# A change to a kernel

A Trainium2 kernel in Tile. Each change is traced through the code before it is run; then its result is given, and at the end why.

## The inputs

From the reference program:

~~~python
D_MODEL = 1024
BATCH = 1
SEQ = 1024
DEPTH = 2
DEC_BATCH = 8
DEC_SEQ = 1
PAST_LEN = 2048
PAGE_SIZE = 128
F32 = jnp.float32
EPS = 1e-6
N_EVEN = (DEPTH + 1) // 2
N_ODD = DEPTH // 2
GDN_HEADS = 4
GDN_DK = 128
GDN_DV = 128
GDN_CONV = 4
GDN_CHUNK = 64
GDN_QKV = GDN_HEADS * (2 * GDN_DK + GDN_DV)
SWA_GROUPS = ((128, 1), (512, 4), (2048, 16))
N_SWA_GROUPS = 3
SWA_HEADS = 4
SWA_HD = 128
SWA_GW = SWA_HEADS * SWA_HD
LRU_WIDTH = D_MODEL
LRU_BLOCKS = 4
LRU_BW = LRU_WIDTH // LRU_BLOCKS
LRU_CONV = 4
LRU_C = 8.0
MEM_LEN = 256
MEM_HEADS = 4
MEM_HD = 128
MEM_W = MEM_HEADS * MEM_HD
EVEN_SIZES = (GDN_QKV, GDN_HEADS * GDN_DV, GDN_HEADS, GDN_HEADS,
              3 * N_SWA_GROUPS * SWA_GW, SWA_GW, MEM_W, MEM_W)
EVEN_IN = sum(EVEN_SIZES)
EVEN_MIX = GDN_HEADS * GDN_DV + SWA_GW + MEM_W
ODD_SIZES = (LRU_WIDTH, LRU_WIDTH, MEM_W, MEM_W)
ODD_IN = sum(ODD_SIZES)
ODD_MIX = LRU_WIDTH + MEM_W
kernel_name = 'hybrid_gdn_dilated_rglru_mem_decoder_step'
~~~

The reference program's inputs, by name, type and shape:

~~~text
x_prompt: float32 [1, 1024, 1024]
x_sample: float32 [8, 1, 1024]
state_gdn: float32 [1, 8, 4, 128, 128]
state_gdn_conv: float32 [1, 8, 3, 1536]
cache_swa1: float32 [1, 8, 128, 2, 4, 128]
cache_swa2: float32 [1, 8, 512, 2, 4, 128]
cache_swa3: float32 [1, 8, 2048, 2, 4, 128]
state_lru: float32 [1, 8, 1024]
state_lru_conv: float32 [1, 8, 3, 1024]
cache_mem: float32 [2, 8, 256, 2, 4, 128]
mem_prompt: float32 [1, 256, 1024]
norm_pre: float32 [2, 1024]
norm_post: float32 [2, 1024]
mem_norm: float32 [2, 1024]
w_mem_kv: float32 [2, 1024, 1024]
w_in_even: float32 [1, 1024, 8200]
w_out_even: float32 [1, 1536, 1024]
gdn_conv_w: float32 [1, 4, 1536]
gdn_a_log: float32 [1, 4]
gdn_dt_bias: float32 [1, 4]
gdn_norm: float32 [1, 128]
w_in_odd: float32 [1, 1024, 3072]
w_out_odd: float32 [1, 1536, 1024]
lru_conv_w: float32 [1, 4, 1024]
lru_conv_b: float32 [1, 1024]
lru_wa: float32 [1, 4, 256, 256]
lru_ba: float32 [1, 4, 256]
lru_wx: float32 [1, 4, 256, 256]
lru_bx: float32 [1, 4, 256]
lru_lambda: float32 [1, 1024]
~~~

## The kernel

This version passes the check below. Parts that the changes do not touch are left out, as marked.

~~~python
from contextlib import ExitStack
import numpy as np
import concourse.bass as bass
from concourse import mybir
F32 = mybir.dt.float32
F32R = mybir.dt.float32r
I32 = mybir.dt.int32
AF = mybir.ActivationFunctionType
ALU = mybir.AluOpType
AX = mybir.AxisListType
PSUM = bass.MemoryType.PSUM
DRAM = bass.MemoryType.DRAM
P = 128
NT = 1032
CH = ((0, 352), (352, 336), (688, 344))
CW = 352
SC = 128.0 ** -0.5
EPS = 1e-6
NEG = -1.0e30
DIL = (1, 4, 16)
LEN = (128, 512, 2048)
def _offsets(spec):
    o, d = 0, {}
    for n, w in spec:
        d[n] = (o, w)
        o += w
    return d, o
CST, NCST = _offsets((("ident", 128), ("ones", 128), ("upper", 128),
                      ("smask", 256), ("gmask", 128), ("lev1", 128), ("lev2", 128),
                      ("selb", 8), ("newm", 1), ("rep32", 32)))
VEC, NVEC = _offsets((("npre", 16), ("npost", 16), ("nmem", 16), ("gnorm", 1), ("gconv", 48),
# ... lines 32 to 35 left out
    def put(n, a):
        o, w = CST[n]
        c[:, o:o + w] = a
# ... lines 39 to 51 left out
def body(ctx, tc, I, O):
    nc = tc.nc
    V, S, G, T = nc.vector, nc.scalar, nc.gpsimd, nc.tensor
    cst = ctx.enter_context(tc.tile_pool(name="cst", bufs=1))
    wp = ctx.enter_context(tc.tile_pool(name="wp", bufs=3))
    dr = ctx.enter_context(tc.tile_pool(name="dr", bufs=1, space=DRAM))
    pp = ctx.enter_context(tc.tile_pool(name="pp", bufs=3, space=PSUM))
    banks = {}
    def split_banks(na, nc_):
        if "es" in banks:
            banks["es"].close()
        es = banks["es"] = ExitStack()
        banks["a"] = es.enter_context(tc.tile_pool(name="pa", bufs=na, space=PSUM, reuse_waits="tile"))
        banks["c"] = es.enter_context(tc.tile_pool(name="pc", bufs=nc_, space=PSUM, reuse_waits="tile"))
    split_banks(2, 3)
    ctx.callback(lambda: banks["es"].close())
    cs = cst.tile([P, NCST], F32, name="cs")
    vec = cst.tile([P, NVEC], F32, name="vec")
    nc.scalar.dma_start(out=cs, in_=I["cst"])
    nc.scalar.dma_start(out=vec, in_=I["vecs"])
    def C(n):
        o, w = CST[n]
        return cs[:, o:o + w]
    def vc(n, i=0, w=1):
        o = VEC[n][0]
        return vec[:, o + i:o + i + w]
    ident, ones, upper = C("ident"), C("ones"), C("upper")
    def ptile(name):
        return banks["a"].tile([P, 512], F32, name=name, tag="a")
    def ctile(name):
        return banks["c"].tile([P, 512], F32, name=name, tag="c")
    def pool(stack, name, side="left"):
        return stack.enter_context(tc.tile_pool(name=name, bufs=1, side=side, reuse_waits="tile"))
    def rsqrt(y, x, t):
        yi = y.bitcast(I32)
        V.tensor_scalar(yi, x.bitcast(I32), 1, None, op0=ALU.logical_shift_right)
        V.tensor_scalar(yi, yi, -1.0, float(0x5F3759DF), op0=ALU.mult, op1=ALU.add)
        for _ in range(3):
            V.tensor_tensor(t, y, y, ALU.mult)
            V.scalar_tensor_tensor(t, t, -0.5, x, ALU.mult, ALU.mult)
            V.scalar_tensor_tensor(y, t, 1.5, y, ALU.add, ALU.mult)
# ... lines 93 to 106 left out
    def load_w(aps, name):
        res = []
        for n, ap in enumerate(aps):
            nk = ap.shape[1]
            w = wp.tile([P, NT], F32, name=f"{name}f{n}", tag="w")[:, :1024].rearrange("p (k c) -> p k c", k=8)
            hi = wp.tile([P, 8, P], F32R, name=f"{name}h{n}", tag="wh")
            lo = wp.tile([P, 8, P], F32R, name=f"{name}l{n}", tag="wl")
            ins = nc.sync.dma_start(out=w[:, :nk], in_=ap)
            loads[0] += 1
            if bulk and loads[0] > 12:
                with tc.issue_after(ins.ins):
                    o, a = bulk.pop()
# ... lines 119 to 123 left out
    def mm3(ps, w, x):
        last = len(w) - 1
        for k, ((wh, wl), (xh, xl)) in enumerate(zip(w, x)):
            T.matmul(ps, wh, xh, start=k == 0, stop=False)
            T.matmul(ps, wh, xl, start=False, stop=False)
            T.matmul(ps, wl, xh, start=False, stop=k == last)
    def proj(aps, x, name, drain, chunks=(0, 1, 2)):
        w = load_w(aps, name)
        for ci in chunks:
            c0 = CH[ci][0]
            n = x[ci][0][0].shape[1]
            ps = pp.tile([P, 512], F32, name=f"{name}p{ci}", tag="pp")
            mm3(ps[:, :n], w, x[ci])
            drain(ci, c0, n, ps[:, :n])
    def tok_rstd(pool, sqs, n, scale, name):
        nb = -(-n // P)
        cols = ctile(f"{name}c")
        x, y, t = (pool.tile([P, 3], F32, name=f"{name}{i}", tag=f"tr{i}", bufs=2) for i in "xyt")
# ... lines 142 to 151 left out
        for b in range(nb):
            o, w = b * P, min(P, n - b * P)
            dg = pool.tile([P, P], F32, name=f"{name}d{b}", tag="dg", bufs=2)
# ... lines 155 to 157 left out
    def chan_rstd(pool, xc, n, name):
        sqs = []
        for k in range(8):
            sq = pool.tile([P, CW], F32, name=f"{name}sq{k}", tag=f"sq{k % 2}", bufs=1 if k % 2 else 4)
            S.activation(sq[:, :n], xc[k], AF.Square)
            if k % 2:
                V.tensor_tensor(sqs[-1][:, :n], sqs[-1][:, :n], sq[:, :n], ALU.add)
            else:
                sqs.append(sq)
        return tok_rstd(pool, sqs, n, 1.0 / 1024.0, name)
    def norm_split(pool, xc, n, gname, gi, rs, outs, name, hb=2):
        for k in range(8):
            hf = pool.tile([P, CW], F32, name=f"{name}hf{k}", tag="hf", bufs=hb)
            V.scalar_tensor_tensor(hf[:, :n], xc[k], vc(gname, gi * 8 + k), rs, ALU.mult, ALU.mult)
            hi, lo = outs[k]
            S.copy(hi, hf[:, :n])
            (V if k % 2 else G).tensor_tensor(lo, hf[:, :n], hi, ALU.subtract)
    kts, vts = {}, {}
    x1d = dr.tile([P, 8, NT], F32, name="x1d")
    mixd = {l: dr.tile([P, 12, 1024], F32, name=f"mixd{l}") for l in range(2)}
    def new_h(pool, l):
        return [[(pool.tile([P, n], F32R, name=f"h{l}h{ci}{k}")[:, :], pool.tile([P, n], F32R, name=f"h{l}l{ci}{k}")[:, :])
                 for k in range(8)] for ci, (_, n) in enumerate(CH)]
    def mem_pair(pool, name):
        mh = pool.tile([P, 8, 256], F32R, name=f"mh{name}")
        ml = pool.tile([P, 8, 256], F32R, name=f"ml{name}")
        return mh, ml, [[(mh[:, k, :], ml[:, k, :]) for k in range(8)]]
    memd = dr.tile([P, 8, 256], F32, name="memd")
    def mem_norm(pool):
        xm = pool.tile([P, 8, 256], F32, name="xm", tag="xm")
# ... lines 188 to 193 left out
        rk = pool.tile([P, 256], F32, name="mrk")
        V.tensor_copy(rk, rs)
        def late():
            for k in range(8):
                V.scalar_tensor_tensor(xk[k], xk[k], vc("nmem", 8 + k), rk, ALU.mult, ALU.mult)
            nc.scalar.dma_start(out=memd, in_=xm)
        return o0, late
    def mem_reload(pool):
        mh, ml, o = mem_pair(pool, "r")
        for i in range(2):
            mf = wp.tile([P, NT], F32, name=f"mrl{i}", tag="w")[:, :1024].rearrange("p (k t) -> p k t", k=4)
            nc.sync.dma_start(out=mf, in_=memd[:, i * 4:i * 4 + 4])
            S.copy(mh[:, i * 4:i * 4 + 4], mf)
            V.tensor_tensor(ml[:, i * 4:i * 4 + 4], mf, mh[:, i * 4:i * 4 + 4], ALU.subtract)
        return o
    def mem_kv(l, outs, pool, part=None):
        if part != 1:
            kts[l] = cst.tile([P, 4, 256], F32, name=f"kt{l}", tag="kt", bufs=1)
            vts[l] = cst.tile([P, 2, 4, P], F32, name=f"vt{l}", tag="vt", bufs=1)
        kt, vt = kts[l], vts[l]
        for h in range(4 if part != 1 else 0):
            def dk(ci, c0, n, ps, h=h):
                S.copy(kt[:, h, :], ps)
# ... lines 217 to 219 left out
        for h in range(4 if part != 0 else 0):
            vf = pool.tile([P, 256], F32, name=f"vf{l}{h}", tag="vf", bufs=2)
            def dv(ci, c0, n, ps, vf=vf):
                S.copy(vf, ps)
# ... lines 224 to 229 left out
    def silu_drain(pool, dst, dst_s, name):
        def f(ci, c0, n, ps):
            th = pool.tile([P, CW], F32, name=f"{name}t{ci}", tag="th", bufs=2)
            S.activation(th[:, :n], ps, AF.Tanh, scale=0.5)
            npr = min(n, 1024 - c0)
            V.scalar_tensor_tensor(dst[:, c0:c0 + npr], th[:, :npr], 1.0, ps[:, :npr], ALU.add, ALU.mult)
            if npr < n:
                V.scalar_tensor_tensor(dst_s, th[:, npr:n], 1.0, ps[:, npr:n], ALU.add, ALU.mult)
        return f
    def mem_attend(pool, l, h, q, gate, mix):
        kt, vt = kts[l], vts[l]
        nm = pool.tile([P, 8], F32, name=f"nm{l}{h}", tag="nm", bufs=2)
        lt = pool.tile([P, 8], F32, name=f"lt{l}{h}", tag="lt", bufs=2)
        for half in range(2):
            pr = pool.tile([P, 4, 256], F32, name=f"pm{l}{h}{half}", tag="pm", bufs=2)
# ... lines 245 to 263 left out
            for kb in range(2):
# ... lines 265 to 267 left out
                st = pool.tile([P, 512], F32, name=f"mpt{l}{h}{half}{kb}", tag="mpt", bufs=2)
# ... lines 269 to 272 left out
    def cached(pool, pieces, nrow, gate, mix, name):
        ng = len(pieces)
        sc = pool.tile([P, ng, nrow], F32, name=f"{name}sc", tag=f"csc{nrow}", bufs=2)
        for g, (qb, kload, _) in enumerate(pieces):
            kt = pool.tile([P, nrow, P], F32, name=f"{name}k{g}", tag="ckv", bufs=3)
# ... lines 278 to 282 left out
        sm = pool.tile([P, 32], F32, name=f"{name}sm", tag="csm", bufs=2)
# ... lines 284 to 286 left out
        mr = pool.tile([1, 8, 17], F32, name=f"{name}mr", tag="mr", bufs=1)
# ... lines 288 to 290 left out
        mq = pool.tile([1, P], F32, name=f"{name}mq", tag="mq", bufs=1)
# ... lines 292 to 295 left out
        op = pool.tile([P, ng, P], F32, name=f"{name}op", tag=f"op{nrow}", bufs=1)
        for g, (_, _, vload) in enumerate(pieces):
            vt = pool.tile([P, nrow, P], F32, name=f"{name}v{g}", tag="ckv", bufs=3)
# ... lines 299 to 308 left out
    def token_rows(pool, cols, nrows, scr, name):
        ps = ctile(f"{name}t")
        T.transpose(ps[:nrows, :P], cols, ident)
        rows = pool.tile([nrows, P], F32, name=f"{name}r", tag=f"rows{nrows}", bufs=2)
        S.copy(rows, ps[:nrows, :P])
        nc.sync.dma_start(out=scr, in_=rows)
        return rows
    def bcast_rows(pool, scr, name, tag):
        qb = pool.tile([P, P], F32, name=name, tag=tag, bufs=3)
        nc.sync.dma_start(out=qb, in_=scr[:, None, :].broadcast_to([8, 16, P]))
        return qb
    qms = [cst.tile([P, 4, 8], F32, name=f"qms{l}") for l in range(2)]
    gms = [cst.tile([P, 4, 8], F32, name=f"gms{l}") for l in range(2)]
    mixs = [cst.tile([P, 12, 8], F32, name=f"mixs{l}") for l in range(2)]
    def mem_cached(pool, l, h):
        scr = dr.tile([8, P], F32, name=f"qmd{l}{h}")
        token_rows(pool, qms[l][:, h, :], 8, scr, f"mq{l}{h}")
        qb = bcast_rows(pool, scr, f"mqb{l}{h}", "cqb")
        src = I["cache_mem"][l].rearrange("b (j r) c h d -> (b j) r c h d", r=16)
        def load(i, c):
            return lambda t: nc.scalar.dma_start(out=t, in_=src[:, i * 8:i * 8 + 8, c, h, :])
        cached(pool, [(qb, load(i, 0), load(i, 1)) for i in range(2)], 8,
               gms[l][:, h, :], mixs[l][:, 8 + h, :], f"mc{l}{h}")
    def mem_query(l, h, x, wq, q):
        def dq(ci, c0, n, ps):
            npr = min(n, 1024 - c0)
            S.copy(q[:, c0:c0 + npr], ps[:, :npr])
            if npr < n:
                S.copy(qms[l][:, h, :], ps[:, npr:n])
        proj([wq], x, f"wq{l}{h}", dq)
    def mem_gate(pool, l, h, x, wg):
        gt = pool.tile([P, 1024], F32, name=f"gm{l}{h}", tag="gm")
        proj([wg], x, f"wg{l}{h}", silu_drain(pool, gt, gms[l][:, h, :], f"gm{l}{h}"))
        return gt
    def mem_branch(pool, l, h, gt, q):
        mix = pool.tile([P, 1024], F32, name=f"mm{l}{h}", tag="mm")
        mem_attend(pool, l, h, q, gt, mix)
        nc.scalar.dma_start(out=mixd[l][:, 8 + h, :], in_=mix)
        return mix
    sqkv = cst.tile([P, 4, 3, 3, 8], F32, name="sqkv")
    sgs = cst.tile([P, 4, 8], F32, name="sgs")
    wbh = cst.tile([P, 8, 8], F32R, name="wbh")
    wbl = cst.tile([P, 8, 8], F32R, name="wbl")
    def gate_weights(pool):
        wb = pool.tile([P, 8, 8], F32, name="wb")
        nc.scalar.dma_start(out=wb, in_=I["wba"])
        V.tensor_copy(wbh, wb)
        V.tensor_tensor(wbl, wb, wbh, ALU.subtract)
    def even_gdn(x):
        with ExitStack() as es:
            gp = pool(es, "gp")
            me = pool(es, "me")
            def mem_head(h):
                q = me.tile([P, 1024], F32, name=f"qm0{h}", tag="qm")
                mem_query(0, h, x, I["we"][56 + h], q)
                mem_branch(me, 0, h, mem_gate(me, 0, h, x, I["we"][60 + h]), q)
            s1 = es.enter_context(ExitStack())
            t1 = pool(s1, "t1")
            aqd = dr.tile([4, P, 5, 8, P], F32, name="aqd")
            os_ = gp.tile([P, 4, 8], F32, name="gos")
            gpre = gp.tile([P, 12, 8], F32, name="gpre")
            small = gp.tile([P, 16, 36], F32, name="small")
            def sm(i, w=36):
                return small[:, i, :w]
            def sm3(i):
                return small[:, i, :].rearrange("p (h b) -> p h b", h=4)
            ba = t1.tile([8, NT], F32, name="ba")
            for ci, (c0, n) in enumerate(CH):
                ps = pp.tile([P, 512], F32, name=f"bap{ci}", tag="pp")
                mm3(ps[0:8, :n], [(wbh[:, k, :], wbl[:, k, :]) for k in range(8)], x[ci])
                V.tensor_copy(ba[:, c0:c0 + n], ps[0:8, :n])
            bac = t1.tile([P, 8, 9], F32, name="bac")
# ... lines 381 to 402 left out
            ea = t1.tile([P, 4], F32, name="ea")
# ... lines 404 to 417 left out
            brow = gp.tile([P, 2, 4, 8], F32, name="brow")
            bm = t1.tile([8, 2, 4, 8], F32, name="bm")
# ... lines 420 to 426 left out
            gcp = gp.tile([P, 12, 3], F32, name="gcp")
            def conv_tile(ti, name, tag, t1=t1, bufs=2):
                pre = t1.tile([P, 1035], F32, name=f"pre{ti}", tag="pre", bufs=2)
                V.memset(pre[:, 0:3], 0.0)
                def d(ci, c0, n, ps):
                    S.copy(pre[:, 3 + c0:3 + c0 + n], ps)
# ... lines 433 to 435 left out
                acc = t1.tile([P, 1024], F32, name=f"acc{ti}", tag="acc", bufs=1)
# ... lines 437 to 440 left out
                out = t1.tile([P, 1024], F32, name=name, tag=tag, bufs=bufs)
# ... lines 442 to 444 left out
            def tok_sums(src, dst, h, name, keep=None):
                for half in range(2):
                    ps = ptile(f"{name}{half}")
                    for b in range(4):
                        T.transpose(ps[:, b * P:(b + 1) * P],
                                    src[:, (half * 4 + b) * P:(half * 4 + b + 1) * P], ident)
                    junk = t1.tile([P, P], F32, name=f"{name}j{half}", tag="junk", bufs=1)
                    for b in range(4):
                        S.activation(junk, ps[:, b * P:(b + 1) * P], AF.Square,
                                     accum_out=sm3(dst)[:, h, half * 4 + b:half * 4 + b + 1])
                    if keep is not None:
                        V.tensor_copy(keep[:, half * 512:(half + 1) * 512], ps)
            def l2fac(dst, src, h, mul):
                a, t, y = sm3(src)[:, h, 0:8], sm3(TMP)[:, h, 0:8], sm3(dst)[:, h, 0:8]
                V.tensor_scalar(a, a, 0.25, EPS, op0=ALU.mult, op1=ALU.add)
                rsqrt(y, a, t)
                V.tensor_scalar(y, y, mul, None, op0=ALU.mult)
            for h in range(4):
                kr = conv_tile(4 + h, f"kr{h}", "kr")
                kt_ = t1.tile([P, 1024], F32, name=f"ktok{h}", tag="ktok", bufs=2)
                tok_sums(kr, KS, h, f"kt{h}", keep=kt_)
                l2fac(RK, KS, h, 0.5)
                kb = t1.tile([P, 8, P], F32, name=f"kb{h}", tag="kb")
# ... lines 468 to 472 left out
                kbt = t1.tile([P, 1024], F32, name=f"kbt{h}", tag="kbt")
# ... lines 474 to 480 left out
                aq = t1.tile([P, 2, 8, P], F32, name=f"aq{h}", tag="aq", bufs=1)
# ... lines 482 to 509 left out
            xd = dr.tile([2, 4, 4, 8, 32, 32], F32, name="xd")
            bl = iv.tile([P, 32, 32], F32, name="bl", tag="bl")
            xi = iv.tile([P, 32, 32], F32, name="xi", tag="xi")
            xt = iv.tile([P, 32, 32], F32, name="xtt", tag="bl")
            tm = iv.tile([P, 1024], F32, name="tm", tag="tm")
# ... lines 515 to 529 left out
            for h in range(4):
                vr = conv_tile(8 + h, f"vr{h}", "kr", tv)
                vtok = tv.tile([P, 1024], F32, name=f"vtok{h}", tag="ktok", bufs=2)
# ... lines 533 to 542 left out
            cst_s = t3p.tile([P, 12, 8, 4], F32, name="cst_s")
# ... lines 544 to 546 left out
            sc = t3p.tile([P, 12, 8], F32, name="gsc")
            sc2 = t3p.tile([P, 12, 8], F32, name="gsc2")
# ... lines 549 to 559 left out
            nr = t3p.tile([P, 3, 64], F32, name="gnr")
            V.tensor_scalar(nr[:, 0], ps[:, 0:64], 0.25, EPS, op0=ALU.mult, op1=ALU.add)
            rsqrt(nr[:, 1], nr[:, 0], nr[:, 2])
            kq = t3p.tile([P, 4, 8, 2], F32, name="gkq")
# ... lines 564 to 567 left out
            def load_state(b, name):
                t = t3p.tile([P, 4, P], F32, name=f"{name}{b}", tag="gst", bufs=3)
                nc.scalar.dma_start(out=t, in_=I["state_gdn"][0, b].rearrange("h k v -> k h v"))
                return t
# ... lines 572 to 576 left out
            qkp = t3p.tile([P, 4, 8], F32, name="gqkp")
            V.tensor_tensor(qkp, kq[:, :, :, 0], kq[:, :, :, 1], ALU.mult)
            T.matmul(ks_ps[:, 64:96], ones, qkp.rearrange("p h b -> p (h b)"), start=True, stop=True)
            u = t3p.tile([P, 4, 8], F32, name="gu")
# ... lines 581 to 587 left out
            rep3 = t3p.tile([P, 2, 3, 4, 8], F32, name="grep3")
# ... lines 589 to 594 left out
            kr_ = t3p.tile([96, P], F32R, name="gkr")
            ur = t3p.tile([96, P], F32R, name="gur")
# ... lines 597 to 600 left out
            for b in range(8):
                um = t3p.tile([96, 4, P], F32R, name=f"gum{b}", tag="gum", bufs=2)
# ... lines 603 to 620 left out
            gnh = t3p.tile([P, 1], F32, name="gnh")
            V.tensor_scalar(gnh, vc("gnorm"), 0.5, None, op0=ALU.mult)
            for h in range(4):
                X = t3p.tile([P, 8, P], F32, name=f"gX{h}", tag="gX")
                XT = t3p.tile([P, 8, P], F32, name=f"gXT{h}", tag="gXT")
                BT = t3p.tile([P, 8, P], F32, name=f"gBT{h}", tag="gBT")
                Z = t3p.tile([P, 8, P], F32, name=f"gZ{h}", tag="gZ")
                aqt = [t3p.tile([P, 8, P], F32, name=f"gaq{h}{i}", tag=f"gaq{i}") for i in range(5)]
# ... lines 629 to 657 left out
                uu = t3p.tile([P, 8, P], F32, name=f"guu{h}", tag="gX")
                WT = t3p.tile([P, 8, P], F32, name=f"gWT{h}", tag="gZ")
                kbe = t3p.tile([P, 8, P], F32, name=f"gkbe{h}", tag="gBT")
# ... lines 661 to 674 left out
                kd = t3p.tile([P, 8, P], F32, name=f"gkd{h}", tag="gBT")
                for b in range(8):
                    V.tensor_scalar(kd[:, b], kt3[:, b], sm3(EDL)[:, h, b:b + 1], None, op0=ALU.mult)
                ot = t3p.tile([P, 8, P], F32, name=f"got{h}", tag="gXT")
                Sx = None
                for b in range(8):
# ... lines 681 to 687 left out
                    Sn = t3p.tile([P, P], F32, name=f"gS{h}{b}", tag="gS", bufs=2)
# ... lines 689 to 699 left out
                    junk = t3p.tile([P, P], F32, name=f"gj{h}{b}", tag="junk", bufs=1)
# ... lines 701 to 708 left out
                z = t3p.tile([P, 1024], F32, name=f"gz{h}", tag="gz", bufs=1)
                zs = t3p.tile([P, 8], F32, name=f"gzs{h}", tag="gzs", bufs=1)
                proj([I["we"][12 + h]], x, f"wz{h}", silu_drain(t3p, z, zs, f"gz{h}"))
                mix = t3p.tile([P, 1024], F32, name=f"gmix{h}", tag="gZ", bufs=1)
# ... lines 713 to 724 left out
    def even_swa(x, sh0, sxa, order):
        with ExitStack() as es:
            ca = pool(es, "ca")
            sp = pool(es, "sp")
            wait = []
            def gate_mul(h, acc):
                gt = sp.tile([P, 1024], F32, name=f"sg{h}", tag="sg")
                proj([I["we"][52 + h]], x, f"wb{h}", silu_drain(sp, gt, sgs[:, h, :], f"sg{h}"))
                return gt
            def emit(h, acc, gt):
                V.tensor_tensor(acc, acc, gt, ALU.mult)
                nc.scalar.dma_start(out=mixd[0][:, 4 + h, :], in_=acc)
            for h in range(4):
                P1 = sp.tile([P, 8, 256], F32, name=f"P1{h}", tag="P1")
                P2 = sp.tile([P, 4, 384], F32, name=f"P2{h}", tag="P2")
                P3 = sp.tile([P, 8, P], F32, name=f"P3{h}", tag="P3")
                m = sp.tile([P, 3, 8], F32, name=f"sm{h}", tag="sm", bufs=2)
                nm = sp.tile([P, 3, 8], F32, name=f"snm{h}", tag="snm", bufs=2)
                l = sp.tile([P, 3, 8], F32, name=f"sl{h}", tag="sl", bufs=2)
                vtk = []
                pieces = []
                for g in range(3):
# ... lines 747 to 749 left out
                    for c in range(3):
                        t = sp.tile([P, 1024], F32, name=f"sw{h}{g}{c}", tag="qkv", bufs=5)
                        def d(ci, c0, n, ps, t=t, c=c):
                            npr = n - 8 if ci == 2 else n
                            if dil == 1:
                                S.copy(t[:, c0:c0 + npr], ps[:, :npr])
                            else:
                                o = t[:, :1024].rearrange("p (r n) -> p n r", r=dil)
                                S.copy(o[:, c0 // dil:(c0 + npr) // dil, :],
                                       ps[:, :npr].rearrange("p (n r) -> p n r", r=dil))
                            if ci == 2:
                                V.tensor_copy(sqkv[:, h, c, g, :], ps[:, npr:n])
# ... lines 762 to 769 left out
                                                in_=t[:, :1024].rearrange("p (r n) -> p r n", r=4)[:, :, 128:256])
                        else:
                            nc.scalar.dma_start(out=O["sw3p"][h, c], in_=t[:, :1024])
                    vt = sp.tile([P, 8, P], F32, name=f"svt{h}{g}", tag="svt", bufs=3)
                    for half in range(2):
                        ps = ptile(f"svp{h}{g}{half}")
                        for b in range(4):
                            bb = half * 4 + b
                            T.transpose(ps[:, b * P:(b + 1) * P], v[:, bb * P:(bb + 1) * P], ident)
                        V.tensor_copy(vt[:, half * 4:half * 4 + 4], ps.rearrange("p (b d) -> p b d", b=4))
                    vtk.append(vt)
                    pc = []
                    for bb in range(8):
                        if g == 0:
                            prev = bb > 0
                            dst = P1[:, bb, 0 if prev else P:256]
                        elif g == 1:
                            prev = bb % 2 == 1
                            dst = P2[:, bb // 2, P:384] if prev else P2[:, bb // 2, 0:P]
                        else:
                            prev = False
                            dst = P3[:, bb, :]
                        pc.append((prev, dst))
                    pieces.append(pc)
                    for b2 in range(4):
                        ps = ptile(f"ss{h}{g}{b2}")
                        for b in range(2):
                            bb = b2 * 2 + b
                            prev, dst = pc[bb]
                            w = 256 if prev else P
                            k0 = bb * P - (P if prev else 0)
                            po = ps[:, b * 256:b * 256 + w]
                            T.matmul(po, q[:, bb * P:(bb + 1) * P], k[:, k0:k0 + w], start=True, stop=True)
                            mask = C("gmask") if g == 2 else C("smask")[:, 256 - w:256]
                            V.tensor_tensor_reduce(dst, po, mask, 1.0, NEG, ALU.add, ALU.max,
                                                   accum_out=m[:, g, bb:bb + 1])
                        V.tensor_scalar(nm[:, g, b2 * 2:b2 * 2 + 2], m[:, g, b2 * 2:b2 * 2 + 2], -SC, None,
                                        op0=ALU.mult)
                        for b in range(2):
                            bb = b2 * 2 + b
                            dst = pc[bb][1]
                            S.activation(dst, dst, AF.Exp, bias=nm[:, g, bb:bb + 1], scale=SC,
                                         accum_out=l[:, g, bb:bb + 1])
                sd = dr.tile([2, 2, 1024], F32, name=f"sd{h}", tag="sd", bufs=4)
                fd = dr.tile([2, 1024], F32, name=f"fd{h}", tag="fd", bufs=4)
                for i, src in enumerate((m, l)):
                    for nb in range(2):
                        nc.sync.dma_start(out=sd[0, i, nb * 512:(nb + 1) * 512].rearrange("(n r) -> n r", r=4),
                                            in_=src[:, 1, nb:8:2])
                    o3 = sd[1, i].rearrange("(n r2 a) -> a n r2", r2=8, a=2)
                    for a in range(2):
                        nc.sync.dma_start(out=o3[a], in_=src[a * 64:a * 64 + 64, 2, :])
                al = sp.tile([P, 2, 2, 8], F32, name=f"al{h}", tag="al", bufs=2)
                nc.sync.dma_start(out=al.rearrange("p g i b -> p (g i) b"),
                                    in_=sd.rearrange("g i (b p) -> p (g i) b", p=P))
                mall = sp.tile([P, 4, 8], F32, name=f"mall{h}", tag="mall", bufs=2)
                f = sp.tile([P, 3, 8], F32, name=f"sf{h}", tag="sf", bufs=2)
                V.tensor_tensor(mall[:, 0], m[:, 0], al[:, 0, 0], ALU.max)
                V.tensor_tensor(mall[:, 0], mall[:, 0], al[:, 1, 0], ALU.max)
                V.tensor_tensor(f[:, 0], m[:, 0], mall[:, 0], ALU.subtract)
                V.tensor_tensor(f[:, 1], al[:, 0, 0], mall[:, 0], ALU.subtract)
                V.tensor_tensor(f[:, 2], al[:, 1, 0], mall[:, 0], ALU.subtract)
                S.activation(f, f, AF.Exp, scale=SC)
                V.tensor_tensor(mall[:, 1], f[:, 0], l[:, 0], ALU.mult)
                V.tensor_tensor(mall[:, 2:4], f[:, 1:3], al[:, :, 1], ALU.mult)
                V.tensor_tensor(mall[:, 1], mall[:, 1], mall[:, 2], ALU.add)
                V.tensor_tensor(mall[:, 1], mall[:, 1], mall[:, 3], ALU.add)
                V.reciprocal(mall[:, 1], mall[:, 1])
                V.scalar_tensor_tensor(f, f, 0.5, mall[:, 1:2].broadcast_to([P, 3, 8]), ALU.mult, ALU.mult)
                nc.sync.dma_start(out=fd.rearrange("g (b p) -> p g b", p=P), in_=f[:, 1:3])
                fl = sp.tile([P, 2, 8], F32, name=f"fl{h}", tag="fl", bufs=2)
                for nb in range(2):
                    nc.sync.dma_start(out=fl[:, 0, nb:8:2],
                                      in_=fd[0, nb * 512:(nb + 1) * 512].rearrange("(n r) -> n r", r=4))
                f3 = fd[1].rearrange("(n r2 a) -> a n r2", r2=8, a=2)
                for a in range(2):
                    nc.sync.dma_start(out=fl[a * 64:a * 64 + 64, 1, :], in_=f3[a])
                if wait:
                    emit(*wait, gate_mul(*wait))
                if h != 2:
                    gt = gate_mul(h, None)
                if h == 3:
                    sh0.close()
                    xa = mix_tiles(0, sxa)
                acc = sp.tile([P, 1024], F32, name=f"sacc{h}", tag="sacc", bufs=2)
                for g in range(3):
                    for half in range(2):
                        po = ptile(f"so{h}{g}{half}")
                        for b2 in range(2):
                            tr = ptile(f"st{h}{g}{half}{b2}")
                            cols = []
                            w = 0
                            for b in range(2):
                                bb = half * 4 + b2 * 2 + b
                                prev, dst = pieces[g][bb]
                                fs = f[:, 0, bb:bb + 1] if g == 0 else fl[:, g - 1, bb:bb + 1]
                                V.tensor_scalar(dst, dst, fs, None, op0=ALU.mult)
                                nn = 2 if prev else 1
                                for j in range(nn):
                                    T.transpose(tr[:, w:w + P], dst[:, j * P:(j + 1) * P], ident)
                                    cols.append((bb, bb - (nn - 1 - j), w, j == 0, j == nn - 1))
                                    w += P
                            pt = sp.tile([P, 512], F32, name=f"spt{h}{g}{half}{b2}", tag="spt", bufs=2)
                            S.copy(pt[:, :w], tr[:, :w])
                            for bb, kb, o, st, sp_ in cols:
                                T.matmul(po[:, (bb % 4) * P:(bb % 4 + 1) * P], vtk[g][:, kb, :], pt[:, o:o + P],
                                         start=st, stop=sp_)
                        if g == 0:
                            S.copy(acc[:, half * 512:(half + 1) * 512], po)
                        else:
                            dil = DIL[g]
                            hr = dil // 2
                            a = acc[:, :1024].rearrange("p (n r) -> p r n", r=dil)[:, half * hr:(half + 1) * hr, :]
                            V.tensor_tensor(a, a, po.rearrange("p (r n) -> p r n", r=hr), ALU.add)
                if h == 2:
                    wait = [h, acc]
                else:
                    emit(h, acc, gt)
                if h in (1, 2):
                    swa_cached(ca, h - 1)
                    mem_cached(ca, 0, h - 1)
            for k in order[:-1]:
                mix_load(0, xa, k)
            mix_put(xa, order[-1], acc)
            return xa
    def swa_cached(pool, h):
        scr = dr.tile([3, 3, 8, P], F32, name=f"sqd{h}")
        rows = token_rows(pool, sqkv[:, h].rearrange("p c g b -> p (c g b)"), 72,
                          scr.rearrange("c g b d -> (c g b) d"), f"sr{h}")
        pieces = []
        for g in range(3):
            src = I[f"cache_swa{g + 1}"][0].rearrange("b (j r s) c h d -> (b j) r s c h d", r=8, s=DIL[g])
            for c in range(2):
                r0 = ((c + 1) * 3 + g) * 8
                nc.scalar.dma_start(out=O[f"sw{g + 1}s"][:, LEN[g] - 1, c, h, :], in_=rows[r0:r0 + 8, :])
            def load(c, g=g, src=src):
                def f(t):
                    nc.scalar.dma_start(out=t[:, 0:8, :], in_=src[:, :, 0, c, h, :])
                    G.memset(t[:, 8, :], 0.0)
                    nc.scalar.dma_start(out=t[0:P:16, 8, :], in_=scr[1 + c, g])
                return f
            qb = bcast_rows(pool, scr[0, g], f"sqb{h}{g}", "cqb")
            pieces.append((qb, load(0), load(1)))
        cached(pool, pieces, 9, sgs[:, h, :], mixs[0][:, 4 + h, :], f"sc{h}")
    def odd_lru(x, qs):
        with ExitStack() as es:
            lp = pool(es, "lp")
            for h in range(4):
                mem_query(1, h, x, I["wo"][16 + h], qs[h])
            n8 = lp.tile([P, 8], F32, name="n8")
            e8 = lp.tile([P, 8], F32, name="e8")
            t8 = lp.tile([P, 8], F32, name="t8")
            u8 = lp.tile([P, 8], F32, name="u8")
            lam = vc("lam", 0, 8)
            V.scalar_tensor_tensor(n8, lam, -1.0, lam, ALU.mult, ALU.max)
            S.activation(e8, n8, AF.Exp, scale=-1.0)
            V.tensor_scalar(t8, e8, 2.0, None, op0=ALU.add)
            V.reciprocal(t8, t8)
            V.tensor_tensor(e8, e8, t8, ALU.mult)
            V.tensor_tensor(t8, e8, e8, ALU.mult)
            V.tensor_scalar(u8, t8, 1.0 / 15.0, None, op0=ALU.mult)
            for d in (13, 11, 9, 7, 5, 3):
                V.scalar_tensor_tensor(u8, u8, 1.0 / d, t8, ALU.add, ALU.mult)
            V.scalar_tensor_tensor(u8, u8, 1.0, e8, ALU.add, ALU.mult)
            V.tensor_scalar(n8, lam, -1.0, 0.0, op0=ALU.mult, op1=ALU.max)
            V.scalar_tensor_tensor(n8, u8, 2.0, n8, ALU.mult, ALU.add)
            hb = lp.tile([P, 16], F32, name="hb")
            V.tensor_scalar(hb[:, 0:8], vc("lba", 0, 8), 0.5, None, op0=ALU.mult)
            V.tensor_scalar(hb[:, 8:16], vc("lbx", 0, 8), 0.5, None, op0=ALU.mult)
            V.tensor_scalar(n8, n8, 4.0, None, op0=ALU.mult)
            cs4 = lp.tile([P, 8, 8, 4], F32, name="lcs4")
            nc.scalar.dma_start(out=cs4[:, :, :, 0:3], in_=I["lcs"])
            h0 = lp.tile([P, 8, 8], F32, name="lh0")
            nc.scalar.dma_start(out=h0, in_=I["lru0"])
            lcp = lp.tile([P, 8, 3], F32, name="lcp")
            hl = lp.tile([P, 8], F32, name="lhl")
            hs8 = lp.tile([P, 8, 8], F32, name="lhs8")
            for n in range(4):
                xcs = []
                for m in range(2):
                    ti = n * 2 + m
                    pre = lp.tile([P, 1035], F32, name=f"lpre{ti}", tag="pre", bufs=2)
                    V.memset(pre[:, 0:3], 0.0)
                    def d(ci, c0, w, ps, pre=pre):
                        S.copy(pre[:, 3 + c0:3 + c0 + w], ps)
                    proj([I["wo"][ti]], x, f"wx{ti}", d)
                    G.tensor_copy(cs4[:, ti, :, 3], pre[:, 1027:1035])
                    G.tensor_copy(lcp[:, ti, :], pre[:, 1024:1027])
                    acc = lp.tile([P, NT], F32, name=f"lacc{ti}", tag="acc", bufs=2)
                    V.tensor_scalar(acc[:, :1024], pre[:, 0:1024], vc("lconv", ti * 4), vc("lconvb", ti),
                                    op0=ALU.mult, op1=ALU.add)
                    for j in range(1, 4):
                        V.scalar_tensor_tensor(acc[:, :1024], pre[:, j:j + 1024], vc("lconv", ti * 4 + j),
                                               acc[:, :1024], ALU.mult, ALU.add)
                    V.tensor_scalar(acc[:, 1024:], cs4[:, ti, :, 0], vc("lconv", ti * 4), vc("lconvb", ti),
                                    op0=ALU.mult, op1=ALU.add)
                    for j in range(1, 4):
                        V.scalar_tensor_tensor(acc[:, 1024:], cs4[:, ti, :, j], vc("lconv", ti * 4 + j),
                                               acc[:, 1024:], ALU.mult, ALU.add)
                    hi = lp.tile([P, NT], F32R, name=f"lxh{ti}", tag="lxh", bufs=2)
                    lo = lp.tile([P, NT], F32R, name=f"lxl{ti}", tag="lxl", bufs=2)
                    S.copy(hi, acc)
                    G.tensor_tensor(lo, acc, hi, ALU.subtract)
# ... lines 973 to 975 left out
                for m in range(2):
                    ti = n * 2 + m
                    acc = xcs[m][0]
                    tr = lp.tile([P, NT], F32, name=f"ltr{ti}", tag="tr", bufs=1)
                    tx = lp.tile([P, NT], F32, name=f"ltx{ti}", tag="tx", bufs=1)
                    for w, dst in ((0, tr), (1, tx)):
                        ww = [wl[w * 4 + k * 2 + m] for k in range(2)]
                        for ci, (c0, nn) in enumerate(CH):
                            ps = pp.tile([P, 512], F32, name=f"lg{ti}{w}{ci}", tag="pp")
                            mm3(ps[:, :nn], ww, xs[ci])
                            S.activation(dst[:, c0:c0 + nn], ps[:, :nn], AF.Tanh, scale=0.5,
                                         bias=hb[:, w * 8 + ti:w * 8 + ti + 1])
                    V.tensor_scalar(tr, tr, 1.0, n8[:, ti:ti + 1], op0=ALU.add, op1=ALU.mult)
                    V.scalar_tensor_tensor(tx, tx, 1.0, acc, ALU.add, ALU.mult)
                    a = lp.tile([P, NT], F32, name=f"la{ti}", tag="la", bufs=1)
                    S.activation(a, tr, AF.Exp, scale=-1.0)
                    S.activation(tr, tr, AF.Tanh, scale=0.5)
                    S.activation(tr, tr, AF.Sqrt)
                    V.scalar_tensor_tensor(tr, a, 1.0, tr, ALU.add, ALU.mult)
                    V.scalar_tensor_tensor(tx, tx, 0.5, tr, ALU.mult, ALU.mult)
                    hh = lp.tile([P, NT], F32, name=f"lh{ti}", tag="rr", bufs=1)
                    V.tensor_tensor_scan(hh[:, :1024], a[:, :1024], tx[:, :1024], 0.0, ALU.mult, ALU.add)
                    V.tensor_tensor(hh[:, 1024:], a[:, 1024:], h0[:, ti, :], ALU.mult)
                    V.tensor_tensor(hh[:, 1024:], hh[:, 1024:], tx[:, 1024:], ALU.add)
                    G.tensor_copy(hl[:, ti:ti + 1], hh[:, 1023:1024])
                    G.tensor_copy(hs8[:, ti, :], hh[:, 1024:])
                    gt = lp.tile([P, NT], F32, name=f"lgt{ti}", tag="lgt", bufs=1)
                    proj([I["wo"][8 + ti]], x, f"wgo{ti}", silu_drain(lp, gt, gt[:, 1024:], f"lgt{ti}"))
                    V.scalar_tensor_tensor(gt, hh, 0.5, gt, ALU.mult, ALU.mult)
                    G.tensor_copy(mixs[1][:, ti, :], gt[:, 1024:])
                    nc.scalar.dma_start(out=mixd[1][:, ti, :], in_=gt[:, :1024])
            nc.scalar.dma_start(out=O["lcp"], in_=lcp)
            nc.scalar.dma_start(out=O["lcs"], in_=cs4[:, :, :, 1:4])
            nc.scalar.dma_start(out=O["lru_p"], in_=hl)
            nc.scalar.dma_start(out=O["lru_s"], in_=hs8)
    CA = CH[0][1] + CH[1][1]
    CB = CH[2][1]
    def mix_tiles(l, stack):
        pl = pool(stack, f"mxa{l}", "right")
        return {k: (pl.tile([P, CA], F32R, name=f"mah{l}{k}"), pl.tile([P, CA], F32R, name=f"mal{l}{k}"))
                for k in range(12)}
    def mix_put(xa, k, src):
        hi, lo = xa[k]
        S.copy(hi, src[:, :CA])
        V.tensor_tensor(lo, src[:, :CA], hi, ALU.subtract)
    def mix_load(l, xa, k):
        mf = wp.tile([P, NT], F32, name=f"mf{l}{k}", tag="w")
        nc.sync.dma_start(out=mf[:, :CA], in_=mixd[l][:, k, :CA])
        mix_put(xa, k, mf)
    def out_layer(l, xa, xa_stack, order, late):
        with ExitStack() as so:
            yp = pool(so, f"yp{l}")
            pb = pool(so, f"mxb{l}")
            sc = so.enter_context(ExitStack())
            ca = pool(sc, f"cz{l}")
            xb = {}
            xs = [[tuple(t[:, c0:c0 + n] for t in xa[k]) for k in order] for c0, n in CH[:2]]
            y = {}
            def drain(ci, m, ps, n):
                if m == 0:
                    y[ci] = (yp.tile([P, 8, CW], F32, name=f"y{l}{ci}", tag="y", bufs=2),
                             yp.tile([P, CW], F32, name=f"ya{l}{ci}", tag="ya", bufs=2))
                t, acc = y[ci]
                S.copy(t[:, m, :n], ps)
                if m == 0:
                    S.activation(acc[:, :n], ps, AF.Square)
                else:
                    sq = yp.tile([P, CW], F32, name=f"ysq{l}{ci}{m}", tag="ysq", bufs=2)
                    S.activation(sq[:, :n], ps, AF.Square)
                    V.tensor_tensor(acc[:, :n], acc[:, :n], sq[:, :n], ALU.add)
            def one(m, cis, xx, tag):
                w = load_w([I["wout"][l, m, 0], I["wout"][l, m, 1]], f"wo{l}{m}{tag}")
                w = [w[k] for k in order]
                for ci in cis:
                    n = CH[ci][1]
                    ps = pp.tile([P, 512], F32, name=f"wo{l}{m}p{ci}", tag="pp")
                    mm3(ps[:, :n], w, xx[ci])
                    drain(ci, m, ps[:, :n], n)
            for m in range(8):
                one(m, (0, 1), xs, "a")
                if m and late:
                    late.pop(0)(ca)
            for k in order:
                mf = wp.tile([P, NT], F32, name=f"mg{l}{k}", tag="w")
                nc.sync.dma_start(out=mf[:, :CB - 8], in_=mixd[l][:, k, CA:])
                G.tensor_copy(mf[:, CB - 8:CB], mixs[l][:, k, :])
                hi = pb.tile([P, CB], F32R, name=f"mbh{l}{k}")
                lo = pb.tile([P, CB], F32R, name=f"mbl{l}{k}")
                S.copy(hi, mf[:, :CB])
                V.tensor_tensor(lo, mf[:, :CB], hi, ALU.subtract)
                xb[k] = (hi[:, :], lo[:, :])
            xa_stack.close()
            sc.close()
            nst = ExitStack()
            h1 = new_h(pool(nst, "h1", "right"), 1) if l == 0 else None
            np_ = pool(so, f"np{l}")
            mk1 = mem_reload(np_) if l == 0 else None
            def chain(ci):
                c0, n = CH[ci]
                t, acc = y[ci]
                yk = [t[:, k, :n] for k in range(8)]
                rs = tok_rstd(np_, [acc], n, 1.0 / 1024.0, f"po{l}{ci}")
                for k in range(8):
                    xk = np_.tile([P, CW], F32, name=f"xr{l}{ci}{k}", tag="xk", bufs=2)
                    nc.sync.dma_start(out=xk[:, :n], in_=(I["xT"] if l == 0 else x1d)[:, k, c0:c0 + n])
                    V.scalar_tensor_tensor(yk[k], yk[k], vc("npost", l * 8 + k), rs, ALU.mult, ALU.mult)
                    (V if k % 2 else G).tensor_tensor(yk[k], yk[k], xk[:, :n], ALU.add)
                if l == 0:
                    nc.scalar.dma_start(out=x1d[:, :, c0:c0 + n], in_=t[:, :, :n])
                    rs = chan_rstd(np_, yk, n, f"pr{ci}")
                    norm_split(np_, yk, n, "npre", 1, rs, h1[ci], f"hn{ci}")
                else:
                    nc.sync.dma_start(out=O["yT"][:, :, c0:c0 + n], in_=t[:, :, :n])
            chain(0)
            chain(1)
            for m in range(8):
                one(m, (2,), {2: [xb[k] for k in order]}, "b")
            chain(2)
            if l == 0:
                mem_kv(1, mk1, np_)
        return h1, nst
    sh0 = ExitStack()
    h0 = new_h(pool(sh0, "h0", "right"), 0)
    with ExitStack() as st:
        n0 = pool(st, "n0")
        mk0, mem_late = mem_norm(n0)
        gate_weights(n0)
        for ci, (c0, n) in enumerate(CH):
            xc = n0.tile([P, 8, CW], F32, name=f"x0{ci}", tag="xc", bufs=3)
            nc.sync.dma_start(out=xc[:, :, :n], in_=I["xT"][:, :, c0:c0 + n])
            xk = [xc[:, k, :n] for k in range(8)]
            rs = chan_rstd(n0, xk, n, f"r0{ci}")
            norm_split(n0, xk, n, "npre", 0, rs, h0[ci], f"n0{ci}", 4)
            if ci != 1:
                mem_kv(0, mk0, n0, ci // 2)
        mem_late()
    split_banks(4, 1)
    even_gdn(h0)
    order = [0, 1, 2, 3, 8, 9, 10, 11, 4, 5, 6, 7]
    sxa = ExitStack()
    xa = even_swa(h0, sh0, sxa, order)
    late = [lambda ca, f=f, h=h: f(ca, h) for h in (2, 3) for f in (swa_cached, lambda ca, h: mem_cached(ca, 0, h))]
    h1, sh1 = out_layer(0, xa, sxa, order, late)
    sxa = ExitStack()
    with ExitStack() as st:
        ca = pool(st, "ca1")
        qp = pool(st, "qp")
        qs = [qp.tile([P, 1024], F32, name=f"qm1{h}") for h in range(4)]
        odd_lru(h1, qs)
        mo = pool(st, "mo")
        for h in range(4):
            gt = mem_gate(mo, 1, h, h1, I["wo"][20 + h])
            if h == 3:
                sh1.close()
                xa = mix_tiles(1, sxa)
            mix = mem_branch(mo, 1, h, gt, qs[h])
            if h < 2:
                mem_cached(ca, 1, h)
        for k in range(11):
            mix_load(1, xa, k)
        mix_put(xa, 11, mix)
    late = [lambda ca, h=h: mem_cached(ca, 1, h) for h in (2, 3)]
    out_layer(1, xa, sxa, list(range(12)), late)
_OUTS = {
    "yT": (P, 8, NT), "gdn_p": (4, P, P), "gdn_s": (8, 4, P, P), "gcp": (P, 12, 3), "gcs": (P, 12, 8, 3),
    "sw1p": (4, 2, P, P), "sw2p": (4, 2, P, 4, P), "sw3p": (4, 2, P, 1024),
    "sw1s": (8, 128, 2, 4, P), "sw2s": (8, 512, 2, 4, P), "sw3s": (8, 2048, 2, 4, P),
    "lru_p": (P, 8), "lru_s": (P, 8, 8), "lcp": (P, 8, 3), "lcs": (P, 8, 8, 3),
    "memk": (2, P, 4, 256), "memv": (2, P, 4, 256),
}
def _pack(x):
    a = {k: np.asarray(v) for k, v in x.items()}
    def chan(t):
        return t.reshape(t.shape[0], -1, P).transpose(2, 1, 0)
    def tiles(w, cols, kk):
        w = w[:, cols].reshape(-1, kk, P, len(cols) // P, P)
        return w.transpose(3, 0, 2, 1, 4)
    vec = np.zeros((P, NVEC), np.float32)
    def put(n, v):
        o, w = VEC[n]
        vec[:, o:o + w] = v
    def cv(v):
        return v.reshape(-1, P).T
    put("npre", cv(a["norm_pre"]))
    put("npost", cv(a["norm_post"]))
    put("nmem", cv(a["mem_norm"]))
    put("gnorm", cv(a["gdn_norm"]))
    put("gconv", a["gdn_conv_w"][0].reshape(4, 12, P).transpose(2, 1, 0).reshape(P, 48))
    put("lconv", a["lru_conv_w"][0].reshape(4, 8, P).transpose(2, 1, 0).reshape(P, 32))
    put("lconvb", cv(a["lru_conv_b"]))
    put("lba", cv(a["lru_ba"]))
    put("lbx", cv(a["lru_bx"]))
    put("lam", cv(a["lru_lambda"]))
    put("alog", a["gdn_a_log"])
    put("dtb", a["gdn_dt_bias"])
    cols = np.concatenate([np.arange(0, 2048), np.arange(2056, 8200)])
    we = tiles(a["w_in_even"][0], cols, 8)[:, 0]
    wba = a["w_in_even"][0][:, 2048:2056].reshape(8, P, 8).transpose(1, 0, 2)
    wout = np.stack([tiles(a[n][0], np.arange(1024), 6) for n in ("w_out_even", "w_out_odd")])
    wl = np.stack([a["lru_wa"][0], a["lru_wx"][0]]).reshape(2, 4, 2, P, 2, P)
    xx = np.concatenate([a["x_prompt"][0], a["x_sample"][:, 0]], 0)
    d = {
        "cst": _consts(), "vecs": vec, "xT": chan(xx), "memT": chan(a["mem_prompt"][0]),
        "wmem": np.stack([tiles(a["w_mem_kv"][l], np.arange(1024), 8)[:, 0] for l in range(2)]),
        "we": we, "wba": wba, "wout": wout,
        "wo": tiles(a["w_in_odd"][0], np.arange(3072), 8)[:, 0],
        "wlru": wl.transpose(1, 3, 0, 2, 4, 5).reshape(4, P, 8, P),
        "gcs": a["state_gdn_conv"][0].reshape(8, 3, 12, P).transpose(3, 2, 0, 1),
        "lcs": a["state_lru_conv"][0].reshape(8, 3, 8, P).transpose(3, 2, 0, 1),
        "lru0": a["state_lru"][0].reshape(8, 8, P).transpose(2, 1, 0),
        "state_gdn": a["state_gdn"], "cache_mem": a["cache_mem"],
        "cache_swa1": a["cache_swa1"], "cache_swa2": a["cache_swa2"], "cache_swa3": a["cache_swa3"],
    }
    return {k: np.ascontiguousarray(v) for k, v in d.items()}
def _unpack(r):
    y = r["yT"].transpose(2, 1, 0).reshape(NT, 1024)
    def conv(t):
        return t.transpose(2, 1, 0).reshape(1, 1, 3, -1)
    def convs(t):
        return t.transpose(2, 3, 1, 0).reshape(1, 8, 3, -1)
    def swp(t):
        t = t.reshape(4, 2, P, t.shape[3] if t.ndim == 5 else 1, -1)
        return t.transpose(4, 3, 1, 0, 2).reshape(1, 1, -1, 2, 4, P)
    def mk(t):
        return t.transpose(0, 3, 2, 1)
# ... lines 1201 to 1210 left out
def kernel(**inputs):
# ... lines 1212 to 1216 left out
    I = {n: nc.dram_tensor(n, v.shape, mybir.dt.from_np(v.dtype), kind="ExternalInput").ap()
         for n, v in arrays.items()}
    O = {n: nc.dram_tensor("o_" + n, s, F32, kind="ExternalOutput").ap() for n, s in _OUTS.items()}
# ... lines 1220 to 1224 left out
~~~

## The check

Each version is built for the chip and then run in the instruction-level simulator with its race detector on. The run must end, and the outputs must be finite and agree with the reference within bounds. A version can fail by a data race, a semaphore race, a deadlock, NaN or inf, wrong values, a read of memory that it has not written, or a refusal by the build. The simulator fills memory that was never written with NaN and refuses most reads of bytes that still belong to an earlier tile. Tile gives a tile its slot at its first write; tiles of one tag take their slots in the order in which the code first writes them, while other ready work may be reordered; a deadlock over slots is found when the kernel is built. The race detector takes semaphore waits and drains, with what follows from them, as order. Queue order serves between TensorE's matmuls and transposes, except in the row-tile case below; on another engine it does not order a compute instruction's write after an earlier compute instruction's read, whatever the distance. It also counts as data races, when nothing orders them, two engines on one PSUM bank and 32-partition quadrant, reads included; two matmuls from different row tiles of one tiling mode into one bank and quadrant; and two Pool instructions in which different Q7 cores both read or both write the same 16 partitions, the cores being counted from each operand's start partition. A wait on an engine's compute instruction covers its earlier compute instructions. Most reads of SBUF or PSUM bytes last written under another tensor's name are refused, padding included.

## Change 1, to the kernel above

~~~diff
--- before.py
+++ after.py
@@ -846,6 +846,7 @@
                     nc.sync.dma_start(out=fl[a * 64:a * 64 + 64, 1, :], in_=f3[a])
                 if wait:
                     emit(*wait, gate_mul(*wait))
+                    swa_cached(ca, 0, 2)
                 if h != 2:
                     gt = gate_mul(h, None)
                 if h == 3:
@@ -885,14 +886,14 @@
                     wait = [h, acc]
                 else:
                     emit(h, acc, gt)
-                if h in (1, 2):
-                    swa_cached(ca, h - 1)
-                    mem_cached(ca, 0, h - 1)
+                for f, i in (((mem_cached, 0), (mem_cached, 1)), ((mem_cached, 2), (swa_cached, 0)),
+                             ((mem_cached, 3), (swa_cached, 1)), ())[h]:
+                    f(ca, 0, i)
             for k in order[:-1]:
                 mix_load(0, xa, k)
             mix_put(xa, order[-1], acc)
             return xa
-    def swa_cached(pool, h):
+    def swa_cached(pool, l, h):
         scr = dr.tile([3, 3, 8, P], F32, name=f"sqd{h}")
         rows = token_rows(pool, sqkv[:, h].rearrange("p c g b -> p (c g b)"), 72,
                           scr.rearrange("c g b d -> (c g b) d"), f"sr{h}")
@@ -1053,7 +1054,7 @@
                     drain(ci, m, ps[:, :n], n)
             for m in range(8):
                 one(m, (0, 1), xs, "a")
-                if m and late:
+                if late:
                     late.pop(0)(ca)
             for k in order:
                 mf = wp.tile([P, NT], F32, name=f"mg{l}{k}", tag="w")
@@ -1114,7 +1115,7 @@
     order = [0, 1, 2, 3, 8, 9, 10, 11, 4, 5, 6, 7]
     sxa = ExitStack()
     xa = even_swa(h0, sh0, sxa, order)
-    late = [lambda ca, f=f, h=h: f(ca, h) for h in (2, 3) for f in (swa_cached, lambda ca, h: mem_cached(ca, 0, h))]
+    late = [lambda ca: swa_cached(ca, 0, 3)]
     h1, sh1 = out_layer(0, xa, sxa, order, late)
     sxa = ExitStack()
     with ExitStack() as st:
~~~

### Trace

1. The diff, hunk by hunk.
   - Hunk 1: trip `h == 3` of `even_swa` gains `swa_cached(ca, 0, 2)` after `emit(*wait, gate_mul(*wait))`. It touches `sqkv[:, 2]`, `sgs[:, 2]`, `mixs[0][:, 6]`, DRAM `sqd2`, the `ca` tags, and the `c` PSUM tag.
   - Hunk 2: `if h in (1, 2)` becomes a table indexed by `h`, looping over names `f, i`. `swa_cached` gains a parameter `l`.
   - Hunk 3: `if m and late` becomes `if late` in `out_layer`, for both layers.
   - Hunk 4: `late` for layer 0 becomes one lambda, `swa_cached(ca, 0, 3)`.

2. Coverage of heads. Is every cached piece still made exactly once?
   - Old: trip 1 gives swa 0, mem 0; trip 2 gives swa 1, mem 1; late gives swa 2, mem 2, swa 3, mem 3.
   - New: trip 0 gives mem 0, mem 1; trip 1 gives mem 2, swa 0; trip 2 gives mem 3, swa 1; trip 3 gives swa 2 and, by the empty tuple, nothing at the tail; late gives swa 3.
   - The sets match: swa 0 to 3 and mem 0 to 3. So `mixs[0]` columns 4 to 7 and 8 to 11 are each written once, and the names `sqd{h}` and `qmd0{h}` stay distinct.

3. The table's brackets. Its elements are `((mem_cached, 0), (mem_cached, 1))`, `((mem_cached, 2), (swa_cached, 0))`, `((mem_cached, 3), (swa_cached, 1))` and `()`. Four entries serve `h` = 0..3. The call `f(ca, 0, i)` fits `mem_cached(pool, l, h)` and `swa_cached(pool, l, h)`. `swa_cached` is defined later in `body`, but before `even_swa` is called, so the closure resolves.

4. The name `f` is also the factor tile, `f = sp.tile([P, 3, 8], ..., name=f"sf{h}")`. Can the function reach a tile use? In trip 0 the tile is last used at `fs = f[:, 0, bb:bb + 1] if g == 0`, ahead of the new loop. Trip 1 rebinds `f` to a tile before `V.tensor_tensor(f[:, 0], ...)`. The call added in trip 3 does not use the name. `i` is rebound by `enumerate((m, l))` as well. In `swa_cached`, the inner `def f(t)` is local, and its parameter `l` is never used, so nothing is shadowed. The names hold.

5. Inputs of the moved mem calls. `mem_cached(ca, 0, i)` in trip 0 reads `qms[0][:, i, :]` and `gms[0][:, i, :]`. Who writes them? `dq` writes `qms` through `S.copy(qms[l][:, h, :], ps[:, npr:n])`, and `mem_gate` writes `gms` through `silu_drain`. For layer 0 both are reached only through `mem_head`, local to `even_gdn`. The calls to it are left out. However, `mix_load(0, xa, k)` for k = 8..11 reads `mixd[0]`, which only `mem_branch` in that same helper writes, so all four heads run inside `even_gdn(h0)`, which precedes `even_swa`. Heads 2 and 3 are therefore ready in trips 1 and 2.

6. Inputs of the swa calls.
   - Head 0 in trip 1: `sqkv[:, 0]` and `sgs[:, 0]` were made in trip 0.
   - Head 1 in trip 2: `gate_mul(1)` ran in trip 1.
   - Head 2 is the delicate one, because `if h != 2` skips its gate in trip 2, so `sgs[:, 2, :]` has no value then. In trip 3, `emit(*wait, gate_mul(*wait))` evaluates `gate_mul(2, acc)` first, whose drain at ci = 2 has c0 = 688, n = 344, npr = 336, and so writes the 8 sample columns. The new call comes on the next line. `sqkv[:, 2]` was filled in trip 2 by `V.tensor_copy(sqkv[:, h, c, g, :], ps[:, npr:n])` for c and g = 0..2.
   - Head 3 runs in `out_layer`, after `gate_mul(3, None)`. Every producer comes first in the code, and Tile derives the waits from those accesses.

7. Does the late-bound `wait` fire in earlier trips? It is `[]` in trips 0 to 2, since it is assigned at the tail of trip 2, and it is `[2, acc]` in trip 3. `swa_cached(ca, 0, 2)` therefore runs once.

8. Slots in `ca` of `even_swa`. The old calls already used nrow = 8 and nrow = 9, hence `csc8`, `csc9`, `op8`, `op9`, `ckv` (3 × 9 × 512 = 13824 bytes), `csm`, `mr`, `mq`, `cqb`, `rows8` and `rows72`. The new calls add no tag and no larger shape. `cz0` loses the nrow = 8 tags. `cz1` and `ca1` keep their calls. No pool grows.

9. Could the new placement make a slot cycle? In the h = 3 call, three `cqb` tiles are held against bufs = 3, and three K tiles of `ckv` are followed by three V tiles, the same sequence as the old head 0 call. The body of `cached` is partly left out; its internals do not change. Outside, `gate_mul(2)`'s `sg` tile has its last reader in `emit` before the call, and `gate_mul(3)`'s tile begins after it. No `ptile` or `ctile` is open across the call: `so` and `st` tiles start in the later g loop. With one `c` bank, each `token_rows` transpose is drained by `S.copy(rows, ps[:nrows, :P])`. The call neither writes nor holds `sacc`. Its own work depends on nothing later in code order, so no cycle forms.

10. Closing the stacks in trip 3. `sh0.close()` and `mix_tiles(0, sxa)` follow the new call. The call reads `ca`, `cst` and `dr` memory, not `h0`, which lies on the right side. No read of a closed pool arises.

11. DRAM accesses. `swa_cached` writes `O["sw{g+1}s"][:, LEN[g] - 1, c, h, :]`, disjoint by head. `scr` is a `dr` tile written through `dma_start(out=scr, in_=rows)` on sync and read on sync and scalar. Queue order would not protect a DMA read after a DMA write; the Trainium skill's DMA page requires the completion semaphore. Tile supplies it by tracking the tile. The bulk copies depend on the `load_w` count, whose call sequence is unchanged; their lines are left out.

12. Hunk 3 in `out_layer`. At m = 0, `one(0, (0, 1), xs, "a")` drains both chunks, then `late.pop(0)(ca)` runs. Layer 0 empties its list at m = 0, and `if late` is false for m = 1..7. Layer 1 has two entries, `mem_cached(ca, 1, 2)` and `(1, 3)`, popped at m = 0 and 1 instead of 1 and 2. Their `gms[1]` and `qms[1]` were produced before `out_layer(1, ...)`. `ca` is `cz{l}`, opened before the loop and closed after it. All `mixs[l]` columns precede `G.tensor_copy(mf[:, CB - 8:CB], mixs[l][:, k, :])`.

13. Engine legality and PSUM. No instruction has a new form; the moved ones keep their operands. Nearby matmuls and drains use `pp`, `a` and `c` tiles, and two live tiles never share a bank, so moving a transpose beside a projection brings no bank sharing. Values do not depend on placement.

14. Weighing. No fault was followed to a failure. The riskiest new access is the read of `sgs[:, 2, :]` by `swa_cached(ca, 0, 2)`, closed by `emit(*wait, gate_mul(*wait))` directly above it. What remains open is the unseen part of `cached` under a different scheduling mix. The forecast is that the version passes.

Verdict before the run: it passes the check (chance of passing: 90 in 100).

### Result

The version passed the check.

## Why change 1 passed

A near version read memory that it had not written, or went out of bounds:

~~~text
RuntimeError: Attempt to read data for sbuf tensor sgs_87 (id: 15) accessed memory that's uninitialized
~~~

From that version to this one:

~~~diff
--- before.py
+++ after.py
@@ -845,8 +845,7 @@
                 for a in range(2):
                     nc.sync.dma_start(out=fl[a * 64:a * 64 + 64, 1, :], in_=f3[a])
-                if h == 3:
-                    swa_cached(ca, 0, 2)
                 if wait:
                     emit(*wait, gate_mul(*wait))
+                    swa_cached(ca, 0, 2)
                 if h != 2:
                     gt = gate_mul(h, None)
~~~

The tightest point is `sgs[:, 2, :]`. In trip 2, `if h != 2` skips `gate_mul`, so head 2's gate is not made there. Its only writer is the drain `silu_drain(sp, gt, sgs[:, h, :], ...)` inside `gate_mul(2, acc)`, which runs in trip 3 as the argument of `emit(*wait, gate_mul(*wait))`. The new call `swa_cached(ca, 0, 2)` passes `sgs[:, h, :]` to `cached`, and it stands on the line after, so the write precedes the read in code order and Tile makes the read wait for it.

The near version made the same call under `if h == 3:` ahead of `if wait:`. There the read comes first in code order. Tile tracks dependencies in that order, so nothing makes the read wait for the later write. The message names `sgs_87` as uninitialized, which fits: heads 0 and 1 of `sgs` are written by then, column group 2 is not. That the read was of head 2 is likely, since the message gives no index.

The deciding rule comes from the code's order together with the check's refusal of unwritten bytes. The other input, `sqkv[:, 2]`, is filled in trip 2 and is safe in both placements.

On a chip. No chip run of this version is shown, and a pass in the simulator leaves that open.

The trace in hindsight. The forecast was right. Step 6 decided it: it found that trip 2 skips the gate of head 2 and that `gate_mul(2, acc)` writes the 8 sample columns (c0 = 688, n = 344, npr = 336) just before the call. The near version's message confirms that this order matters. Step 5 inferred the `mem_head` calls from `mix_load` because the calling lines are left out; step 9 rested on the partly left-out `cached`, and step 11 left the bulk copies to unseen lines. The build settles the doubt about a slot cycle, and the pass settles for the simulator the one about mem 0 and mem 1 running in trip 0.

To carry over. When a call that reads a persistent tile is moved in a loop that defers one trip's producer, find the line that writes that trip's columns and check that the call comes after it in code order.
